# A change to a kernel

A Trainium2 kernel in Tile. Each change is traced through the code before it is run; then its result is given, and at the end why.

## The inputs

From the reference program:

~~~python
D_MODEL = 1024
BATCH = 1
SEQ = 1024
DEPTH = 2
GLA_HEADS = 4
GLA_DK = 64
GLA_DV = 128
GLA_GATE_RANK = 16
GLA_TAU = 16.0
GLA_CHUNK = 64
MLA_HEADS = 4
MLA_NOPE = 128
MLA_ROPE = 64
MLA_V = 128
MLA_Q_RANK = 256
MLA_KV_RANK = 128
ROPE_THETA = 10000.0
ATTN_BLOCK = 128
D_GLA = GLA_HEADS * GLA_DV
D_MLA = MLA_HEADS * MLA_V
D_MIX = D_GLA + D_MLA
D_FF = 4 * D_MODEL
N_MOD = 6
RMS_EPS = 1e-6
IN_SIZES = (GLA_HEADS * GLA_DK, GLA_HEADS * GLA_DK, D_GLA, D_GLA, GLA_GATE_RANK,
            MLA_Q_RANK, MLA_KV_RANK, MLA_ROPE)
D_IN = sum(IN_SIZES)
DEPTH_2 = 1
CHUNK = 64
EPS = 1e-6
D_MIX_2 = D_MODEL
HEAD_DIM = 64
A_WIDTH = 3 * D_MIX_2 // 8
A_HEADS = A_WIDTH // HEAD_DIM
A_BLOCK = 128
B_WIDTH = 3 * D_MIX_2 // 8
B_HEADS = B_WIDTH // HEAD_DIM
CONV_WIDTH = 4
LRU_C = 8.0
C_WIDTH = D_MIX_2 - A_WIDTH - B_WIDTH
C_GROUP_DIM = 16
C_GROUPS = C_WIDTH // C_GROUP_DIM
C_STATE = 64
OFF_A_U = 0
OFF_A_V = OFF_A_U + A_WIDTH
OFF_B_X = OFF_A_V + A_WIDTH
N_GROUPS = 4
TOP_K = 2
def setup_inputs(seed=0):
    out = dict(first_inputs(seed))
    for name, value in second_inputs(seed + 1).items():
        if name != "x":
            out[name + "_2"] = value
    return out
def setup_inputs(seed=0):
    import zlib
    import numpy as np
    out = dict(_drawn_inputs(seed))
    spreads = {}
    factors = {'gla_out_norm': 5.075,
     'q_a_norm': 8.0,
     'kv_a_norm': 7.131,
     'q_norm_nope': 8.0,
     'k_norm_nope': 8.0,
     'q_norm_rope': 8.0,
     'k_norm_rope': 8.0,
     'norm_mix_g_2': 4.18,
     'a_v_norm_g_2': 8.0,
     'a_spatial_b_2': 8.0,
     'b_conv_b_2': 4.822,
     'b_rg_b_2': 8.0,
     'b_ig_b_2': 8.0,
     'c_a_re_2': 8.0,
     'c_glu_b_2': 8.0,
     'mix_out_norm_g_2': 5.119,
     'norm_ffn_g_2': 4.619,
     'router_group_b_2': 7.712,
     'router_expert_b_2': 23.343,
     'final_norm_g_2': 8.302}
    for name, (base, spread) in spreads.items():
        noise = np.random.default_rng([zlib.crc32(name.encode()), seed]).standard_normal(out[name].shape)
        drawn = base * np.exp(spread * noise) if base else spread * noise
        out[name] = jnp.asarray(drawn.astype(out[name].dtype))
    for name, factor in factors.items():
        out[name] = (out[name] * factor).astype(out[name].dtype)
    return out
~~~

## The kernel

This version passes the check below. Parts that the changes do not touch are left out, as marked.

~~~python
import numpy as np
from contextlib import ExitStack
import concourse.bass as bass
import concourse.tile as tile
from concourse import mybir
F32 = mybir.dt.float32
F32R = mybir.dt.float32r
I32 = mybir.dt.int32
AF = mybir.ActivationFunctionType
OP = mybir.AluOpType
AX = mybir.AxisListType
PSUM = bass.MemoryType.PSUM
DRAM = bass.MemoryType.DRAM
D = 1024
S = 1024
HALF = 512
EPS = 1e-6
NT = 8
NA, NB_ = 2, 1
LAG1, LAG2 = 1, 3
GLA_LEVELS = (64, 32, 16, 8, 4, 2, 1)
def host_constants():
# ... lines 23 to 28 left out
        same = (p[:, None] // (2 * m)) == (p[None, :] // (2 * m))
# ... lines 30 to 41 left out
    c["k_freq"] = np.tile(inv, 4).astype(np.float32)[:, None]
    return c
class Base:
    def __init__(self, nc, tc, ctx, I):
        self.nc, self.tc, self.ctx, self.I = nc, tc, ctx, I
        e = ctx.enter_context
        self.cp = e(tc.tile_pool(name="cp", bufs=1))
        self.sb = e(tc.tile_pool(name="sb", bufs=1))
        self.pp = e(tc.tile_pool(name="pp", bufs=1, space=PSUM))
        self.dr = e(tc.tile_pool(name="dr", bufs=1, space=DRAM))
        self.cnt = {"X": 8, "Y": 8, "Z": 8, "M": 8, "e": 1, "t2": 4, "tg": 7, "a2": 4, "rl": 3, "bt": 4, "wr": 2, "wh": 2, "wl": 2}
        self.pcnt = {"ps": 4, "pS": 3, "pO": 1}
        self.R = ("X", "Y", "Z", "M")
        self.uid = 0
        self.tab, self.tab_ins = None, []
    def nm(self, s):
        self.uid += 1
        return f"{s}_{self.uid}"
    def pg(self, tag, shape=(128, 1024), dt=F32):
        return self.sb.tile(list(shape), dt, tag=tag, name=self.nm(tag), bufs=self.cnt[tag])
    def t2(self, tag="t2", shape=(128, 512), dt=F32):
        return self.pg(tag, shape, dt)
    def ps(self, tag="ps", shape=(128, 512), dt=F32):
        return self.pp.tile(list(shape), dt, tag=tag, name=self.nm(tag), bufs=self.pcnt[tag])
    def small(self, tag, shape, dt=F32, bufs=4):
        return self.sb.tile(list(shape), dt, tag=tag, name=self.nm(tag), bufs=bufs)
    def const(self, name, shape, dt=F32):
        return self.cp.tile(list(shape), dt, tag=name, name=name)
    def load_const(self, name, src, shape, dt=F32, eng=None):
        t = self.const(name, shape, dt)
        (eng or self.nc.scalar).dma_start(t, src)
        return t
    def mm(self, out, lhsT, rhs, start=True, stop=True):
        self.nc.tensor.matmul(out, lhsT, rhs, start=start, stop=stop)
    def mm3(self, out, terms):
        n = len(terms)
        for i, (wh, wl, xh, xl) in enumerate(terms):
            self.mm(out, wh, xh, start=(i == 0), stop=False)
            self.mm(out, wh, xl, start=False, stop=False)
            self.mm(out, wl, xh, start=False, stop=(i == n - 1))
    def table(self, name):
        with ExitStack() as st:
            for i in self.tab_ins:
                st.enter_context(self.tc.issue_after(i))
            self.tab = self.nc.scalar.preload_act_table_set(name).ins
        self.tab_ins = []
    def act(self, *a, **k):
        if self.tab is None:
            r = self.nc.scalar.activation(*a, **k)
            self.tab_ins = self.tab_ins[-7:] + [r.ins]
            return r
        with self.tc.issue_after(self.tab):
            r = self.nc.scalar.activation(*a, **k)
        self.tab_ins.append(r.ins)
        return r
    def split(self, src, hi, lo):
        self.nc.scalar.activation(hi, src, AF.Copy)
        self.nc.vector.tensor_sub(lo, src, hi)
    def wpage(self, pieces, a, b, eng=None):
        raw = self.pg("wr", (128, a, b))
        for sel, src in pieces:
            self.last_w = (eng or self.nc.sync).dma_start(sel(raw) if sel else raw, src)
        hi, lo = self.pg("wh", (128, a, b), F32R), self.pg("wl", (128, a, b), F32R)
        self.split(raw, hi, lo)
        return hi, lo
    def wcols(self, w, c0, n=128):
        k = w.shape[0] // 128
        return self.wpage([(None, w[:, c0:c0 + n].rearrange("(k p) c -> p k c", p=128))], k, n)
    def rinv(self, psum, n, out, u=None):
        nc = self.nc
        if u is not None:
            self.act(u, psum, AF.Ln, scale=1.0 / n, bias=self.eps)
            self.act(u, u, AF.Exp, scale=-0.5)
            nc.scalar.activation(out, u, AF.Square)
            nc.vector.scalar_tensor_tensor(out, psum, n * EPS, out, op0=OP.add, op1=OP.mult)
            nc.vector.tensor_scalar(out, out, -0.5 / n, 1.5, op0=OP.mult, op1=OP.add)
            nc.vector.tensor_mul(out, out, u)
            return
        self.act(out, psum, AF.Ln, scale=1.0 / n, bias=self.eps)
        self.act(out, out, AF.Exp, scale=-0.5)
    def setup_consts(self):
        nc = self.nc
        I = self.I
        self.ident = self.load_const("ident", I["k_ident"], (128, 128))
        self.ones = self.const("ones", (128, 128))
        nc.vector.memset(self.ones, 1.0)
        self.eps = self.const("eps", (128, 1))
        nc.vector.memset(self.eps, EPS)
        self.one = self.ones[:, 0:1]
    def sigmoid_(self, out, x):
        self.act(out, x, AF.Exp, scale=-1.0)
        self.act(out, out, AF.Ln, bias=self.one)
        self.act(out, out, AF.Exp, scale=-1.0)
class Block1(Base):
    def setup_block1(self):
# ... lines 137 to 139 left out
        for a in range(2):
            for r in range(2):
                rs = slice(64 * r, 64 * r + 64)
                nc.vector.memset(self.hmask[rs, a:a + 1], 1.0 if a == r else 0.0)
                nc.vector.memset(self.hbias[rs, a:a + 1], 0.0 if a == r else -1e4)
        self.xd = [self.dr.tile([128, 1024], F32, tag=f"xd{i}", name=f"xd{i}") for i in range(NT)]
        self.sgd = [self.dr.tile([128, 1024], F32, tag=f"sgd{i}", name=f"sgd{i}") for i in range(4)]
        self.god = [self.dr.tile([128, 1024], F32, tag=f"god{i}", name=f"god{i}") for i in range(4)]
        self.lc = [{"mod": self.const(f"mod{l}", (128, 48))} for l in range(2)]
    def load_block1(self):
        nc, I = self.nc, self.I
# ... lines 151 to 172 left out
    def cond(self):
        nc, I = self.nc, self.I
        c = self.const("c", (128, 8))
        nc.scalar.dma_start(c, I["c"][0].rearrange("(k p) -> p k", p=128))
        self.cnd = self.const("cnd", (128, 8))
        self.silu_ins = nc.scalar.activation(self.cnd, c, AF.Silu)
    def ada_bias(self, l):
        nc = self.nc
        br = self.t2("rl", (48, 128))
        nc.scalar.dma_start(br, self.I["b_ada"][l].rearrange("(k p) -> k p", p=128))
        p = self.ps("pO")
        nc.tensor.transpose(p[:, 0:48], br, self.ident[0:48, 0:48])
        nc.vector.tensor_copy(self.lc[l]["mod"], p[:, 0:48])
    def ada_steps(self, l, js, tags=("wr",)):
        nc, I = self.nc, self.I
        mod = self.lc[l]["mod"]
        for j in js:
            p = self.ps("pO")
            for q in range(2):
                c0 = j * 1024 + q * 512
                acc = self.t2("rl")
                for k4 in range(4):
                    raw = self.pg(tags[k4 % len(tags)], (128, 2, 512))
                    nc.sync.dma_start(raw, I["w_ada"][l, k4 * 256:k4 * 256 + 256, c0:c0 + 512].rearrange("(k p) c -> p k c", p=128))
                    for i in range(2):
                        kt = 2 * k4 + i
                        c = self.cnd[:, kt:kt + 1]
                        if kt == 0:
                            nc.vector.tensor_scalar_mul(acc, raw[:, i, :], c)
                        else:
                            nc.vector.scalar_tensor_tensor(acc, raw[:, i, :], c, acc, op0=OP.mult, op1=OP.add)
                    yield
                for i in range(4):
                    self.mm(p[:, 4 * q + i:4 * q + i + 1], acc[:, 128 * i:128 * i + 128], self.one)
            m = mod[:, 8 * j:8 * j + 8]
            nc.vector.scalar_tensor_tensor(m, p[:, 0:8], 1.0 if j in (1, 4) else 0.0, m, op0=OP.add, op1=OP.add)
    def modc(self, l, j, kt):
        return self.lc[l]["mod"][:, 8 * j + kt:8 * j + kt + 1]
    def load_x(self):
        nc, I = self.nc, self.I
        x = I["x"][0]
        self.x = [self.pg(self.R[0]) for _ in range(NT)]
        for hf in range(2):
            rows = []
            for i in range(4):
                r = self.pg(self.R[3])
                t = hf * 4 + i
                nc.scalar.dma_start(r, x[t * 128:t * 128 + 128, :])
                rows.append(r)
            for kt in range(NT):
                p = self.ps()
                for i in range(4):
                    nc.tensor.transpose(p[:, 128 * i:128 * i + 128], rows[i][:, kt * 128:kt * 128 + 128], self.ident)
                dst = self.x[kt][:, hf * HALF:hf * HALF + HALF]
                if kt % 2:
                    nc.vector.tensor_copy(dst, p)
                else:
                    nc.scalar.activation(dst, p, AF.Copy)
                self.x_done(kt, hf, False)
            self.norm_half(hf, *self.adaptive(0, 0))
        with self.tc.issue_after(self.last_lo.ins):
            for kt in range(NT):
                nc.gpsimd.dma_start(self.xd[kt], self.x[kt])
    def x_done(self, kt, hf, spill):
        nc = self.nc
        x = self.x[kt][:, hf * HALF:hf * HALF + HALF]
        if spill:
            nc.gpsimd.dma_start(self.xd[kt][:, hf * HALF:hf * HALF + HALF], x)
        if kt == 0:
            self.sq = [self.t2("bt")]
            nc.scalar.activation(self.sq[0], x, AF.Square)
            return
        sq = self.t2()
        nc.scalar.activation(sq, x, AF.Square)
        if kt < NT - 1:
            nc.vector.tensor_add(self.sq[0], self.sq[0], sq)
        else:
            self.sq.append(sq)
    def norm_half(self, hf, s1, sh):
        nc = self.nc
        hs = slice(hf * HALF, hf * HALF + HALF)
        p = self.ps("pO")
        for i, t in enumerate(self.sq):
            self.mm(p, self.ones, t, start=(i == 0), stop=(i == 1))
        r = self.t2()
        self.rinv(p, D, r)
        if hf == 0:
            self.h = [None, None]
        self.h[hf] = []
        for kt in range(NT):
            pg = self.pg(self.R[1 + hf], dt=F32R)
            hi, lo = pg[:, 0:HALF], pg[:, HALF:]
            a = self.t2()
            nc.vector.scalar_tensor_tensor(a, self.x[kt][:, hs], s1(kt), r, op0=OP.mult, op1=OP.mult)
            if sh is None:
                nc.scalar.activation(hi, a, AF.Copy)
                (nc.gpsimd if kt % 2 else nc.vector).tensor_sub(lo, a, hi)
            elif kt % 2:
                nc.scalar.activation(a, a, AF.Identity, bias=sh(kt))
                nc.scalar.activation(hi, a, AF.Copy)
                self.last_lo = nc.gpsimd.tensor_sub(lo, a, hi)
            else:
                nc.scalar.activation(hi, a, AF.Identity, bias=sh(kt))
                nc.vector.scalar_tensor_tensor(lo, a, sh(kt), hi, op0=OP.add, op1=OP.subtract)
            self.h[hf].append((hi, lo))
    def adaptive(self, l, j):
        return lambda kt: self.modc(l, j + 1, kt), lambda kt: self.modc(l, j, kt)
    def rope_tables(self):
        nc, I = self.nc, self.I
        Z = self.R[2]
        pi = self.pg(Z, dt=I32)
        nc.gpsimd.dma_start(pi, I["positions"].to_broadcast([128, 1024]))
        fr = self.load_const("freq", I["k_freq"], (128, 1), eng=nc.gpsimd)
        ang = self.pg(Z)
        nc.vector.tensor_copy(ang, pi)
        nc.vector.tensor_scalar_mul(ang, ang, fr)
        k = self.pg(Z)
        magic = 12582912.0
        nc.vector.tensor_scalar_mul(k, ang, float(np.float32(1.0 / (2 * np.pi))))
        nc.vector.tensor_scalar_add(k, k, magic)
        nc.vector.tensor_scalar_add(k, k, -magic)
        c1 = 6.28125
        c2 = float(np.float32(np.round((2 * np.pi - c1) * 2 ** 22) / 2 ** 22))
        c3 = float(np.float32(2 * np.pi - c1 - c2))
        self.two_pi = (c1, c2, c3)
        for c in self.two_pi:
            nc.vector.scalar_tensor_tensor(ang, k, -c, ang, op0=OP.mult, op1=OP.add)
        pic = float(np.float32(3.1415925))
        nc.vector.tensor_scalar(ang, ang, -pic, pic, op0=OP.max, op1=OP.min)
        sn = self.pg(Z)
        cs = self.pg(Z)
        hp = self.hp = self.const("hp", (128, 1))
        nc.vector.memset(hp, float(np.float32(np.pi / 2)))
        nc.scalar.activation(sn, ang, AF.Sin)
        nc.scalar.activation(k, ang, AF.Abs)
        last = nc.scalar.activation(cs, k, AF.Sin, scale=-1.0, bias=hp)
        self.snd = self.dr.tile([128, 1024], F32, tag="snd", name="snd")
        self.csd = self.dr.tile([128, 1024], F32, tag="csd", name="csd")
        nc.gpsimd.dma_start(self.snd, sn)
        nc.gpsimd.dma_start(self.csd, cs)
        with self.tc.issue_after(last.ins):
            with self.tc.issue_after(self.silu_ins.ins):
                nc.scalar.preload_act_table_set("natural_log_exp_and_others")
    def proj(self, page, hf, p, m=128):
        wh, wl = page
        self.mm3(p, [(wh[:, kt, :m], wl[:, kt, :m], *self.h[hf][kt]) for kt in range(NT)])
    def weave(self, *streams):
        streams = list(streams)
        while streams:
            for st in list(streams):
                for _ in range(st[1]):
                    if next(st[0], self) is self:
                        streams.remove(st)
                        break
    def mixer(self, l, side=None):
        nc, I = self.nc, self.I
        X, H0, H1, W = self.R
        lc = self.lc[l]
        w = I["w_in"][l]
        HS = [slice(0, HALF), slice(HALF, S)]
        def aside(n):
            if side is not None:
                for _ in range(n):
                    with self.tc.issue_after(self.last_w.ins):
                        next(side, None)
        wk = w.rearrange("(k p) c -> p k c", p=128)
        tga = [None, None]
        raw = [[None, None] for _ in range(3)]
        def low_units(hf):
            pa = self.wpage([(lambda r: r[:, :, 0:64], wk[:, :, 1936:2000]),
                             (lambda r: r[:, :, 64:80], wk[:, :, 1536:1552])], 8, 80)
            p = self.ps()
            self.proj(pa, hf, p[0:80, :], 80)
            tga[hf] = self.t2("tg")
            nc.scalar.activation(tga[hf][0:80, :], p[0:80, :], AF.Copy)
            yield
            for i, c0 in enumerate((1552, 1680, 1808)):
                page = self.wcols(w, c0)
                p = self.ps()
                self.proj(page, hf, p)
                raw[i][hf] = self.t2("tg")
                nc.vector.tensor_copy(raw[i][hf], p)
                aside(1)
                yield
        gq = [self.pg(X) for _ in range(2)]
        gk = [self.pg(X) for _ in range(2)]
        ready = set()
        def qk_units(T):
            for dst, c00, sc in ((gq, 0, 0.125), (gk, 256, 1.0)):
                page = self.wcols(w, c00 + 128 * T)
                for hf in range(2):
                    p = self.ps()
                    self.proj(page, hf, p)
                    nc.scalar.activation(dst[T][:, HS[hf]], p, AF.Copy, scale=sc)
                    aside(1)
                    yield
            ready.add(("qk", T))
# ... lines 370 to 389 left out
        def decays(hf):
            wg = self.t2("rl", (128, 256))
            nc.gpsimd.dma_start(wg[64:80], I["w_gate_up"][l])
            for T in range(2):
                p = self.ps("pS")
                self.mm(p, wg[64:80, 128 * T:128 * T + 128], tga[hf][64:80, :])
                z = self.t2()
                nc.scalar.activation(z, p, AF.Identity, bias=lc["bg"][:, T:T + 1])
                e = self.t2()
                nc.scalar.activation(e, z, AF.Abs)
                nc.scalar.activation(e, e, AF.Exp, scale=-1.0)
                nc.scalar.activation(e, e, AF.Ln, bias=self.one)
                nc.vector.scalar_tensor_tensor(e, z, 0.0, e, op0=OP.min, op1=OP.subtract)
                b = self.t2("bt")
                for c in range(4):
                    cc = slice(128 * c, 128 * c + 128)
                    nc.vector.tensor_tensor_scan(b[:, cc], self.ones, e[:, cc], 0.0, op0=OP.mult, op1=OP.add)
                bt[T][hf] = b
                yield
        wq = I["w_q_up"][l].rearrange("(k p) (h c) -> p k h c", p=128, c=192)
        def pe_units():
            ppe = self.wpage([(lambda r, k=k: r[:, k, :].rearrange("p (h c) -> p h c", c=64), wq[:, k, :, 128:192]) for k in range(2)], 2, 256)
            for hf in range(2):
# ... lines 413 to 415 left out
                for i in range(2):
                    cc = slice(128 * i, 128 * i + 128)
                    p = self.ps()
                    self.mm3(p, [(ppe[0][:, k, cc], ppe[1][:, k, cc], mqh[k][:, HS[hf]], mql[k][:, HS[hf]]) for k in range(2)])
# ... lines 420 to 422 left out
        def ropes():
            while "pe" not in ready:
                yield
            for hf in range(2):
                cs = self.t2("rl")
                sn = self.t2("rl")
                nc.gpsimd.dma_start(cs, self.csd[:, HS[hf]])
                nc.gpsimd.dma_start(sn, self.snd[:, HS[hf]])
                for page, gain in ((kpe, lc["kr"]), (qpe[0], lc["qr"]), (qpe[1], lc["qr"])):
                    t = page[:, HS[hf]]
# ... lines 433 to 438 left out
                    self.mm(p, self.rot, t)
                    nc.vector.tensor_mul(u, p, sn)
                    nc.gpsimd.tensor_mul(t, t, cs)
                    nc.gpsimd.tensor_add(t, t, u)
                    yield
        for _ in low_units(0):
# ... lines 445 to 449 left out
        def gv_units(hf):
            accs = [self.ps() for _ in range(4)]
            for k2 in range(4):
                wh, wl = self.wpage([(None, w[k2 * 256:k2 * 256 + 256, 512:1024].rearrange("(k p) c -> p k c", p=128))], 2, 512)
                for i in range(4):
                    ts = slice(i * 128, i * 128 + 128)
                    for j in range(2):
                        kt = 2 * k2 + j
# ... lines 458 to 467 left out
        def gva(t, head):
            return gv[t // 2][:, (t % 2) * 512 + 128 * head:(t % 2) * 512 + 128 * head + 128]
        state = [None, None]
        atts = {}
        def gla_in(hf, T):
# ... lines 473 to 478 left out
            for a in range(2):
                nc.vector.tensor_scalar_mul(qm[a], q, self.hmask[:, a:a + 1])
            att = atts[hf, T] = [self.t2("a2") for _ in range(2)]
            for a in range(2):
                p = self.ps("pS")
                for c in range(4):
                    cc = slice(128 * c, 128 * c + 128)
                    self.mm(p[:, cc], k[:, cc], qm[a][:, cc])
                nc.vector.tensor_mul(att[a].rearrange("p (c t) -> p c t", t=128), p.rearrange("p (c t) -> p c t", t=128),
                                     self.ident[:, None, :].to_broadcast([128, 4, 128]))
            yield
            for li, m in enumerate(GLA_LEVELS):
                P = self.t2("tg")
# ... lines 492 to 498 left out
                for a in range(2):
                    nc.scalar.activation(Rq[:, a, :].rearrange("p (n m) -> p n m", m=m), Pv[:, :, 1, :], AF.Exp, scale=1.0 / 16,
                                         bias=self.hbias[:, a:a + 1])
                nc.scalar.activation(Pv[:, :, 0, :], Pv[:, :, 0, :], AF.Exp, scale=1.0 / 16)
                eng = nc.gpsimd if li % 2 else nc.vector
                eng.tensor_mul(Rq.rearrange("p a (n m) -> p a n m", m=m), Rq.rearrange("p a (n m) -> p a n m", m=m),
# ... lines 505 to 509 left out
                for a in range(2):
                    dst = att[a].rearrange("p (c n u m) -> p c n u m", c=4, u=2, m=m)[:, :, :, 1, :]
                    src = p.rearrange("p (c a n m) -> p c a n m", c=4, a=2, m=m)[:, :, a, :, :]
                    msk = self.levels[:, li:li + 1, :].rearrange("p o (n m) -> p o n m", m=m).to_broadcast([128, 4, 64 // m, m])
                    nc.vector.copy_predicated(dst, msk, src)
                yield
        def gla_out(hf, T):
# ... lines 517 to 523 left out
            dec = self.small("dec", (128, 4), bufs=8)
            nc.scalar.activation(dec, b4[:, :, 127], AF.Exp, scale=1.0 / 16)
            kd = self.t2("tg")
            kd4 = kd.rearrange("p (c t) -> p c t", t=128)
            nc.vector.tensor_sub(kd4, b4[:, :, 127:128].to_broadcast([128, 4, 128]), b4)
            nc.scalar.activation(kd, kd, AF.Exp, scale=1.0 / 16)
            nc.gpsimd.tensor_mul(kd, kd, k)
            pkd = self.ps("pS")
# ... lines 532 to 536 left out
            for a in range(2):
                nc.scalar.activation(qd[a], b, AF.Exp, scale=1.0 / 16, bias=self.hbias[:, a:a + 1])
                nc.gpsimd.tensor_mul(qd[a], qd[a], q)
            yield
            for cp in range(2):
                po = self.ps("pS" if cp else "pO")
                for c in (2 * cp, 2 * cp + 1):
                    t = hf * 4 + c
                    cc = slice(128 * c, 128 * c + 128)
                    for a in range(2):
                        oc = slice(256 * a + 128 * (c % 2), 256 * a + 128 * (c % 2) + 128)
                        if t > 0:
                            self.mm(po[:, oc], state[T], qd[a][:, cc], start=True, stop=False)
# ... lines 550 to 567 left out
                for a in range(2):
                    t0 = hf * HALF + 256 * cp
                    nc.gpsimd.dma_start(self.god[2 * T + a][:, t0:t0 + 256], r[:, 256 * a:256 * a + 256])
                yield
        def go_units():
            for e in range(4):
                page = self.wcols(w, 1024 + 128 * e)
                for hf in range(2):
# ... lines 576 to 584 left out
                    yield
        scale = float(192 ** -0.5)
        mh, ml = [None] * 8, [None] * 8
        live = [True]
        def gla_steps():
            yield from chain(*(f(hf, T) for f, hf, T in (
                (gla_in, 0, 0), (gla_in, 0, 1), (gla_out, 0, 0), (gla_in, 1, 0), (gla_out, 0, 1), (gla_in, 1, 1),
                (gla_out, 1, 0), (gla_out, 1, 1))))
            live[0] = False
        def gla_gate(head, hf):
            if hf == 0:
                mh[head], ml[head] = self.pg(X, dt=F32R), self.pg(X, dt=F32R)
            o, sg = self.t2("rl"), self.t2("rl")
            nc.gpsimd.dma_start(o, self.god[head][:, HS[hf]])
            nc.gpsimd.dma_start(sg, self.sgd[head][:, HS[hf]])
            nc.gpsimd.tensor_mul(o, o, sg)
            self.split(o, mh[head][:, HS[hf]], ml[head][:, HS[hf]])
        def mla_steps():
# ... lines 603 to 607 left out
            for t in range(8):
                ts = slice(128 * t, 128 * t + 128)
                p = self.ps()
                self.mm3(p, [(mkh[:, ts], mkl[:, ts], kvh[:, :, 128:256], kvl[:, :, 128:256])])
# ... lines 612 to 614 left out
            def mva(t, head):
                return mv[t // 2][:, (t % 2) * 512 + 128 * head:(t % 2) * 512 + 128 * head + 128]
            ups = {}
            def mla_up(head):
# ... lines 619 to 621 left out
                for hf in range(2):
                    for dst, gain, terms in (
                        (qn, lc["qn"], [(pqn[0][:, k, 128 * head:128 * head + 128], pqn[1][:, k, 128 * head:128 * head + 128],
                                         mqh[k][:, HS[hf]], mql[k][:, HS[hf]]) for k in range(2)]),
# ... lines 626 to 633 left out
                        self.rinv(pss, 128, r, sq)
                        nc.vector.scalar_tensor_tensor(dst[:, HS[hf]], p, gain, r, op0=OP.mult, op1=OP.mult)
                        yield
            yield from mla_up(0)
            coming = None
            outs = {}
            def attn_a(head, qb):
                qn, kn = ups[head]
                hb = slice(64 * (head % 2), 64 * (head % 2) + 64)
                qp = qpe[head // 2]
                qs = slice(128 * qb, 128 * qb + 128)
                nk = (qb + 1) * 128
                st = self.small("st", (128, 8), bufs=6)
                nb = (nk + 511) // 512
                banks, prs = [], []
                for bi in range(nb):
                    n = min(512, nk - 512 * bi)
                    ks = slice(512 * bi, 512 * bi + n)
                    p = self.ps("ps" if live[0] else "pS")
                    self.mm(p[:, :n], qn[:, qs], kn[:, ks], start=True, stop=False)
# ... lines 654 to 658 left out
                if nb == 2:
                    nc.vector.tensor_tensor(st[:, 0:1], st[:, 0:1], st[:, 1:2], op=OP.max)
                nc.vector.tensor_scalar_mul(st[:, 2:3], st[:, 0:1], -scale)
                for bi, (p, n) in enumerate(banks):
                    pr = self.t2("t2" if live[0] else "tg")
                    nc.scalar.activation(pr[:, :n], p[:, :n], AF.Exp, scale=scale, bias=st[:, 2:3], accum_out=st[:, 3 + bi:4 + bi])
                    prs.append((pr, n))
                if nb == 2:
# ... lines 667 to 669 left out
            def attn_b(head, qb, state_):
# ... lines 671 to 673 left out
                out, on = outs[head]
                oc = slice(128 * (qb % 4), 128 * (qb % 4) + 128)
                for bi, (pr, n) in enumerate(prs):
                    pt = self.ps()
# ... lines 678 to 684 left out
                    for j in range(n // 128):
                        kb = 4 * bi + j
                        self.mm(out[:, oc], pts[:, 128 * j:128 * j + 128], mva(kb, head), start=(kb == 0), stop=(kb == qb))
                nc.scalar.activation(on[:, oc], out[:, oc], AF.Copy, scale=st[:, 5:6])
                if qb % 4 == 3:
                    hf = qb // 4
# ... lines 691 to 721 left out
        for hf in range(2):
# ... lines 723 to 731 left out
    def mlp(self, l, following, side=None):
        nc, I = self.nc, self.I
        A = self.R[3]
        HS = [slice(0, HALF), slice(HALF, S)]
        wu, wd = I["w_mlp_up"][l], I["w_mlp_down"][l]
        NC = 16
        acts = {}
        def aside(n):
            if side is not None:
                for _ in range(n):
                    with self.tc.issue_after(self.last_w.ins):
                        next(side, None)
        def up(c, hfs):
# ... lines 745 to 747 left out
            for j in range(2):
# ... lines 749 to 757 left out
                aside(1)
        def down(c, hfs, last=False):
            ah, al = acts[c][:2], acts[c][2:]
            for q in range(2):
                wh, wl = self.wpage([(None, wd[256 * c:256 * c + 256, 512 * q:512 * q + 512].rearrange("(k p) c -> p k c", p=128))], 2, 512)
                for hf in hfs:
                    for i in range(4):
                        ct = 4 * q + i
                        cc = slice(128 * i, 128 * i + 128)
                        p = self.ps()
                        self.mm3(p, [(wh[:, j, cc], wl[:, j, cc], ah[j][:, HS[hf]], al[j][:, HS[hf]]) for j in range(2)])
                        nc.vector.scalar_tensor_tensor(self.x[ct][:, HS[hf]], p, self.modc(l, 5, ct), self.x[ct][:, HS[hf]],
                                                       op0=OP.mult, op1=OP.add)
                        if last:
                            self.x_done(ct, hf, True)
                aside(1)
        for hf in range(2):
# ... lines 775 to 780 left out
        for hf in range(2):
# ... lines 782 to 784 left out
def host_constants2():
    c = {}
    p = np.arange(128)
    c["k_e16"] = np.tile(np.eye(16, dtype=np.float32), (2, 1))
    return c
class Block2(Block1):
    def setup_block2(self):
        nc, I = self.nc, self.I
# ... lines 793 to 809 left out
        for n in ("xr", "xi", "yr", "yi", "pc", "ps"):
            dd[n] = self.dr.tile([128, 8, 128], F32, tag="s5" + n, name="s5" + n)
        dd["k"] = self.dr.tile([16, 16, 240], F32, tag="s5k", name="s5k")
        dd["m"] = self.dr.tile([128, 16, 128], F32, tag="s5m", name="s5m")
    def norm2(self):
        return lambda kt: self.c2["nm"][:, kt:kt + 1], None
    def s5_prep(self):
        nc, I = self.nc, self.I
        V, G, ACT = nc.vector, nc.gpsimd, nc.scalar
        dq = nc.gpsimd
        W = self.t2("tg", (128, 64, 8))
        n_ = [0]
        def new(k=1):
            r = W[:, n_[0]:n_[0] + k, :]
            n_[0] += k
            return r[:, 0, :] if k == 1 else r
        are, aim, dt = new(), new(), new()
# ... lines 827 to 831 left out
        u, v, w = new(), new(), new()
        def exp_tanh(dst, src, scale, tmp, tmp2):
            self.act(tmp, src, AF.Tanh, scale=scale)
            V.tensor_scalar(tmp2, tmp, -1.0, 1.0, op0=OP.mult, op1=OP.add)
            V.reciprocal(tmp2, tmp2)
            V.scalar_tensor_tensor(dst, tmp, 1.0, tmp2, op0=OP.add, op1=OP.mult)
        exp_tanh(dt, dt, 1.0 / 16, u, v)
        for _ in range(3):
            V.tensor_mul(dt, dt, dt)
        al, be = new(), new()
# ... lines 842 to 858 left out
        V.memset(pi[:, 0, :], 0.0)
        self.act(pi[:, 1, :], be, AF.Sin)
        ACT.activation(u, be, AF.Abs)
        self.act(pr[:, 1, :], u, AF.Sin, scale=-1.0, bias=self.hp)
        def cmul_steps(dr, di, ar, ai, br, bi, tmp, eng):
            eng.tensor_mul(dr, ar, br)
            eng.tensor_mul(tmp, ai, bi)
            yield
            eng.tensor_sub(dr, dr, tmp)
            eng.tensor_mul(di, ar, bi)
            yield
            eng.tensor_mul(tmp, ai, br)
            eng.tensor_add(di, di, tmp)
            yield
        def cmul(*a):
            for _ in cmul_steps(*a):
                pass
        X = new(8)
# ... lines 877 to 919 left out
        for i in range(2):
            for th in range(2):
                nc.tensor.transpose(p[:, 256 * i + 128 * th:256 * i + 128 * th + 128], cv[:, i, th], self.ident)
            for a in range(2):
                rs = slice(64 * a, 64 * a + 64)
                V.tensor_copy(ct[rs, i], p[rs, 256 * i:256 * i + 256].rearrange("p (t a c) -> p a t c", a=2, c=16)[:, a])
        yield
# ... lines 927 to 935 left out
        for th in range(2):
# ... lines 937 to 940 left out
            yield from cmul_steps(xr, xi, ar, ai, br, bi, t1, G)
            for src, nme in ((xr, "xr"), (xi, "xi")):
                p = self.ps("pO")
                for T in range(4):
                    nc.tensor.transpose(p[:, 128 * T:128 * T + 128], src[:, T].rearrange("p s c -> p (s c)"), self.ident)
                o = self.t2("bt", (128, 4, 128))
                ACT.activation(o.rearrange("p t c -> p (t c)"), p, AF.Copy)
# ... lines 948 to 973 left out
        for th in range(2):
# ... lines 975 to 979 left out
            for a in range(2):
                dst = self.s5d["k"].rearrange("(t a) c j -> a c t j", a=2)[a, :, 4 * th:4 * th + 4, :]
                dq.dma_start(dst[:, :, 0:112], zz[16 * a:16 * a + 16])
                dq.dma_start(dst[:, :, 112:240], kt[16 * a:16 * a + 16])
        yield
        kd = self.s5d["k"].rearrange("g c j -> c g j")
# ... lines 986 to 1013 left out
    def s5_x(self, w):
# ... lines 1015 to 1017 left out
        for gi in range(2):
            page = self.wcols(w, 1536 + 128 * gi)
            for hf in range(2):
                p = self.ps()
                self.proj(page, hf, p)
                nc.scalar.activation(raw[gi][:, HALF * hf:HALF * hf + HALF], p, AF.Copy)
        for gi in range(2):
            for q in range(2):
                p = self.ps("pS")
                for j in range(4):
                    src = raw[gi].rearrange("p (k s) -> p s k", s=8)[:, 4 * q + j, :]
                    nc.tensor.transpose(p[:, 128 * j:128 * j + 128], src, self.ident)
                for j in range(4):
# ... lines 1031 to 1037 left out
    def s5(self, xt, th):
        nc, I = self.nc, self.I
        V, G, ACT = nc.vector, nc.gpsimd, nc.scalar
        dq = nc.gpsimd
        T0 = 4 * th
        def load(nme, tag):
            t = self.t2(tag, (128, 4, 128))
            dq.dma_start(t, self.s5d[nme][:, T0:T0 + 4, :])
            return t
# ... lines 1047 to 1064 left out
        vr, vi, t1, t2 = (self.t2("tg") for _ in range(4))
# ... lines 1066 to 1071 left out
        wr, wi = self.t2("tg"), self.t2("tg")
        for T in range(4):
            cc = slice(128 * T, 128 * T + 128)
            R = self.c2["R"][:, T0 + T:T0 + T + 1].to_broadcast([128, 128])
# ... lines 1076 to 1082 left out
        t1, t2 = self.t2("tg"), self.t2("tg")
# ... lines 1084 to 1090 left out
        M = self.pg(self.R[0], (128, 8, 128))
# ... lines 1092 to 1103 left out
    def s5_gelu(self, ytm):
        nc = self.nc
        V, ACT = nc.vector, nc.scalar
# ... lines 1107 to 1122 left out
        nc, I = self.nc, self.I
# ... lines 1124 to 1126 left out
        for hf in range(2):
# ... lines 1128 to 1137 left out
    def lru_prep(self):
        nc = self.nc
        V, ACT = nc.vector, nc.scalar
        lam = self.c2["lam"]
        W = self.const("c2lw", (128, 4, 3))
# ... lines 1143 to 1145 left out
        self.act(s, s, AF.Sigmoid, scale=-1.0)
# ... lines 1147 to 1160 left out
        nc, I = self.nc, self.I
# ... lines 1162 to 1186 left out
    def lru_gates(self, bx, gt):
        nc = self.nc
        V, G, ACT = nc.vector, nc.gpsimd, nc.scalar
# ... lines 1190 to 1215 left out
    def lru_scan(self, bx, rt):
        nc = self.nc
        V, G, ACT = nc.vector, nc.gpsimd, nc.scalar
# ... lines 1219 to 1234 left out
    def sgu_sum(self, vt, hf):
        ss = self.ps("pO")
        for j in range(3):
            sq = self.t2()
            self.nc.scalar.activation(sq, vt[j][:, HALF * hf:HALF * hf + HALF], AF.Square)
            self.mm(ss, self.ones, sq, start=(j == 0), stop=(j == 2))
        return ss
    def sgu(self, vt, hf):
        nc = self.nc
        V, G, ACT = nc.vector, nc.gpsimd, nc.scalar
        hs = slice(HALF * hf, HALF * hf + HALF)
# ... lines 1246 to 1271 left out
        hs = slice(HALF * hf, HALF * hf + HALF)
# ... lines 1273 to 1284 left out
    def mixer2(self):
        nc, I = self.nc, self.I
        V, G, ACT = nc.vector, nc.gpsimd, nc.scalar
        A, B, C, W = self.R
        w = I["w_in_2"][0]
        HS = [slice(0, HALF), slice(HALF, S)]
        GELU, LNEXP = "gelu_apprx_tanh_and_others", "natural_log_exp_and_others"
        def proj3(dst, c0, act, fn, hfs=(0, 1)):
            for j in range(3):
                page = self.wcols(w, c0 + 128 * j)
                for hf in hfs:
                    p = self.ps()
                    self.proj(page, hf, p)
                    act(dst[j][:, HS[hf]], p, fn)
# ... lines 1299 to 1319 left out
        for hf in range(2):
# ... lines 1321 to 1324 left out
        for hf in range(2):
# ... lines 1326 to 1338 left out
        for hf in range(2):
# ... lines 1340 to 1347 left out
CAP = (3, 3, 2, 2, 2, 2) + (1,) * 10
NB = sum(CAP)
NOV = 10
NBLK = NB + NOV
BASE = tuple(int(v) for v in np.cumsum((0,) + CAP[:-1]))
ORDER = (0, 6, 2, 7, 8, 3, 9, 10, 4, 11, 12, 5, 13, 14, 15, 1)
def host_constants3():
    c = {}
    p = np.arange(128)
    c["k_before"] = (p[:, None] < p[None, :]).astype(np.float32)
    e = np.arange(16)
    row = np.concatenate([(e[None, :] < e[:, None]).astype(np.float32).ravel(),
                          np.array(CAP, np.float32) * 128, np.array(BASE, np.float32) * 128,
                          np.arange(128, dtype=np.float32), (np.arange(8)[:, None] * 128 + 0 * np.arange(1)[None]).ravel().astype(np.float32),
                          np.array([4, 3, 2, 1], np.float32)])
    c["k_route"] = row.astype(np.float32)[None, :]
    return c
NROUTE = 256 + 16 + 16 + 128 + 8 + 4
class Block3(Block2):
    def setup_block3(self):
        nc, I = self.nc, self.I
        g = nc.gpsimd
        self.hnd = self.dr.tile([1024, 1024], F32, tag="hnd", name="hnd")
        self.ysd = self.dr.tile([NBLK * 128, 1024], F32, tag="ysd", name="ysd")
        self.ovd = self.dr.tile([128, NOV], I32, tag="ovd", name="ovd")
        z = self.pg("e")
        nc.gpsimd.memset(z, 0.0)
        for j in range(NB, NBLK):
            g.dma_start(self.ysd[128 * j:128 * j + 128, :], z)
    def moe_load(self):
        nc, I = self.nc, self.I
# ... lines 1379 to 1382 left out
        self.before = pack[:, 0:128]
# ... lines 1384 to 1393 left out
        wr = self.wrt = pack[:, 160:320].rearrange("p (k e) -> p k e", e=20)
# ... lines 1395 to 1399 left out
    def rt_part(self, a, n):
        return self.rt[:, a:a + n]
    def moe_begin(self):
        g = self.nc.gpsimd
        self.xt = [self.pg(self.R[3]) for _ in range(NT)]
        self.ss = self.small("r_ss", (128, 8, 2), bufs=1)
        self.rstd = self.small("r_r", (128, 8), bufs=1)
        self.gain = self.t2("tg"), self.t2("tg")
        for q in range(2):
            g.dma_start(self.gain[q], self.I["norm_ffn_g_2"][:, 512 * q:512 * q + 512].to_broadcast([128, 512]))
        self.lt = self.ps("pO", (128, 8, 20))
    def moe_half(self, hf):
        nc, I = self.nc, self.I
        V, ACT = nc.vector, nc.scalar
        hs = slice(HALF * hf, HALF * hf + HALF)
# ... lines 1415 to 1441 left out
    def moe_route(self):
        nc, I = self.nc, self.I
        V, G, ACT = nc.vector, nc.gpsimd, nc.scalar
        A, B, C, W = self.R
# ... lines 1446 to 1461 left out
        L = sm("L", (128, 8, 20))
        V.tensor_mul(L, self.lt, self.rstd[:, :, None].to_broadcast([128, 8, 20]))
        V.tensor_add(L, L, self.rb[:, None, :].to_broadcast([128, 8, 20]))
        w4 = self.rt_part(424, 4)
        def first(dst, v, m, tmp, tm):
            V.reduce_max(m, v, axis=AX.X)
            V.tensor_tensor(tmp, v, m[:, :, None].to_broadcast([128, 8, 4]), op=OP.is_equal)
            V.tensor_mul(tmp, tmp, w4[:, None, :].to_broadcast([128, 8, 4]))
            V.reduce_max(tm, tmp, axis=AX.X)
            V.tensor_tensor(dst, tmp, tm[:, :, None].to_broadcast([128, 8, 4]), op=OP.is_equal)
# ... lines 1472 to 1499 left out
        E = [sm("E0", n16), sm("E1", n16)]
# ... lines 1501 to 1503 left out
        H = sm("H", n16)
# ... lines 1505 to 1535 left out
        for dst, c0 in ((cap, 256), (base, 272)):
# ... lines 1537 to 1570 left out
        self.slot = []
# ... lines 1572 to 1595 left out
    def rinv_small(self, s, out, u):
        nc = self.nc
        V, ACT = nc.vector, nc.scalar
        V.tensor_scalar(s, s, 1.0 / D, EPS, op0=OP.mult, op1=OP.add)
        self.act(u, s, AF.Ln)
        self.act(u, u, AF.Exp, scale=-0.5)
        V.tensor_mul(out, u, u)
        V.tensor_mul(out, out, s)
        V.tensor_scalar(out, out, -0.5, 1.5, op0=OP.mult, op1=OP.add)
        V.tensor_mul(out, out, u)
    def gather_x(self, idx):
# ... lines 1607 to 1618 left out
        return hi, lo
    def weight(self, src):
        nc = self.nc
        raw = self.pg(self.R[1], (128, 2, 512))
        nc.sync.dma_start(raw, src.rearrange("o (k p) c -> p (o k) c", p=128))
        hi, lo = self.pg(self.R[0], (128, 2, 512), F32R), self.pg(self.R[0], (128, 2, 512), F32R)
        self.split(raw, hi, lo)
        return hi, lo
    def gate_up(self, ev, xs):
        nc, I = self.nc, self.I
# ... lines 1629 to 1641 left out
        hs = []
# ... lines 1643 to 1648 left out
    def turn(self, hs):
        nc = self.nc
        ht = []
        for h in hs:
            p = self.ps("pO")
            for j in range(4):
                nc.tensor.transpose(p[:, 128 * j:128 * j + 128], h[:, 128 * j:128 * j + 128], self.ident)
            hi, lo = self.t2("tg", dt=F32R), self.t2("tg", dt=F32R)
            self.split(p, hi, lo)
            ht.append((hi, lo))
        return ht
    def down(self, ev, ht, store):
        nc, I = self.nc, self.I
# ... lines 1662 to 1678 left out
        nc, I = self.nc, self.I
        def gather(r):
            return [self.gather_x(self.tok[:, BASE[r] + b:BASE[r] + b + 1]) for b in range(CAP[r])]
        def store(r):
            def f(b, q, o):
                r0 = 128 * (BASE[r] + b)
                (nc.sync if r == ORDER[-1] else nc.gpsimd).dma_start(self.ysd[r0:r0 + 128, 512 * q:512 * q + 512], o)
            return f
# ... lines 1687 to 1700 left out
    def moe_overflow(self):
        nc = self.nc
        n = nc.values_load(self.nov[0:1, 0:1], min_val=0, max_val=NOV)
        with self.tc.For_i(0, n, 1) as i:
            ev = nc.sync.value_load(self.ovi[0:1, bass.ds(i, 1)], min_val=0, max_val=15)
            idx = self.small("oidx", (128, 1), I32, 1)
            nc.sync.dma_start(idx, self.ovd[:, bass.ds(i, 1)])
            hs = self.gate_up(ev, [self.gather_x(idx)])
            self.down(ev, self.turn(hs), lambda b, q, o: nc.sync.dma_start(
                self.ysd[bass.ds(i * 128 + NB * 128, 128), 512 * q:512 * q + 512], o))
    def moe_combine(self, out):
        nc, I = self.nc, self.I
        V, G, ACT = nc.vector, nc.gpsimd, nc.scalar
# ... lines 1714 to 1738 left out
    def run(self, out):
        self.block1()
        self.mixer2()
        self.moe_route()
        self.moe_experts()
        self.moe_overflow()
        self.moe_combine(out)
# ... lines 1746 to 1751 left out
        for _ in self.ada_steps(0, (0, 1), (self.R[1], self.R[1], self.R[1], self.R[2])):
# ... lines 1753 to 1762 left out
    def side1(self):
        self.table("silu_and_others")
        yield from self.s5_prep()
        self.table("sigmoid_and_others")
        self.lru_prep()
        self.table("natural_log_exp_and_others")
        yield
        yield from self.mixer2_load()
        yield from self.moe_load()
def kernel(**inputs):
# ... lines 1773 to 1778 left out
    I = {n: nc.dram_tensor(n, a.shape, mybir.dt.from_np(a.dtype), kind="ExternalInput").ap() for n, a in arrays.items()}
    out = nc.dram_tensor("out_0_dram", (1, S, D), F32, kind="ExternalOutput").ap()
# ... lines 1781 to 1786 left out
~~~

## The check

Each version is built for the chip and then run in the instruction-level simulator with its race detector on. The run must end, and the outputs must be finite and agree with the reference within bounds. A version can fail by a data race, a semaphore race, a deadlock, NaN or inf, wrong values, a read of memory that it has not written, or a refusal by the build. The simulator fills memory that was never written with NaN and refuses most reads of bytes that still belong to an earlier tile. Tile gives a tile its slot at its first write; tiles of one tag take their slots in the order in which the code first writes them, while other ready work may be reordered; a deadlock over slots is found when the kernel is built.

## Change 1, to the kernel above

~~~diff
--- before.py
+++ after.py
@@ -217,7 +217,7 @@
             for i in range(4):
                 r = self.pg(self.R[3])
                 t = hf * 4 + i
-                nc.scalar.dma_start(r, x[t * 128:t * 128 + 128, :])
+                (nc.sync if hf else nc.scalar).dma_start(r, x[t * 128:t * 128 + 128, :])
                 rows.append(r)
             for kt in range(NT):
                 p = self.ps()
@@ -233,6 +233,9 @@
         with self.tc.issue_after(self.last_lo.ins):
             for kt in range(NT):
                 nc.gpsimd.dma_start(self.xd[kt], self.x[kt])
+            for dst, src in zip((self.snd, self.csd), self.rope_sc):
+                for i in range(2):
+                    nc.gpsimd.dma_start(dst[:, HALF * i:HALF * i + HALF], src[i])
     def x_done(self, kt, hf, spill):
         nc = self.nc
         x = self.x[kt][:, hf * HALF:hf * HALF + HALF]
@@ -299,17 +302,19 @@
             nc.vector.scalar_tensor_tensor(ang, k, -c, ang, op0=OP.mult, op1=OP.add)
         pic = float(np.float32(3.1415925))
         nc.vector.tensor_scalar(ang, ang, -pic, pic, op0=OP.max, op1=OP.min)
-        sn = self.pg(Z)
-        cs = self.pg(Z)
+        sn = [self.t2("a2") for _ in range(2)]
+        cs = [self.t2("a2") for _ in range(2)]
+        hs = [slice(0, HALF), slice(HALF, S)]
         hp = self.hp = self.const("hp", (128, 1))
         nc.vector.memset(hp, float(np.float32(np.pi / 2)))
-        nc.scalar.activation(sn, ang, AF.Sin)
+        for i in range(2):
+            nc.scalar.activation(sn[i], ang[:, hs[i]], AF.Sin)
         nc.scalar.activation(k, ang, AF.Abs)
-        last = nc.scalar.activation(cs, k, AF.Sin, scale=-1.0, bias=hp)
+        for i in range(2):
+            last = nc.scalar.activation(cs[i], k[:, hs[i]], AF.Sin, scale=-1.0, bias=hp)
         self.snd = self.dr.tile([128, 1024], F32, tag="snd", name="snd")
         self.csd = self.dr.tile([128, 1024], F32, tag="csd", name="csd")
-        nc.gpsimd.dma_start(self.snd, sn)
-        nc.gpsimd.dma_start(self.csd, cs)
+        self.rope_sc = sn, cs
         with self.tc.issue_after(last.ins):
             with self.tc.issue_after(self.silu_ins.ins):
                 nc.scalar.preload_act_table_set("natural_log_exp_and_others")
~~~

### Trace

1. The hunks, in order.
- `load_x`, row loads: for `hf == 1` the four `x` row loads move from the scalar queue to the sync queue. Tag M, [128,1024] F32.
- `load_x`, tail: inside `issue_after(self.last_lo.ins)`, four gpsimd DMAs write halves of `snd` and `csd` from `self.rope_sc`.
- `rope_tables`, tiles: `sn` and `cs` change from one Z page each to two [128,512] tiles each, tag `a2`; `hs` is new.
- `rope_tables`, compute: each Sin activation is split into two 512-column activations; `last` is now the second cosine half.
- `rope_tables`, stores: the two gpsimd stores are removed and `self.rope_sc = sn, cs` is kept instead.

2. Row loads. `r = self.pg(self.R[3])` uses tag M with 8 slots. Trips are hf=0, i=0..3 (t=0..3, scalar) and hf=1, i=0..3 (t=4..7, sync). That makes 8 tiles, the same as before. The last slice is `x[896:1024, :]`, within 1024 rows. Could a transpose read a row before it lands? `nc.tensor.transpose(p[...], rows[i][...], self.ident)` reads the same tile that the DMA writes, so Tile places the wait on that DMA whichever queue issued it. The Trainium skill's DMA page says that the SP and ACT queues run on the same 16 engines and that the completion semaphore, not the queue, is the ordering. `x` is an external input that nothing writes, so no other order was carried by the scalar queue.

3. Could the sync queue be held by something waiting on these rows? Sync carries the `ada_steps` raw loads (tags Y, Y, Y, Z) and the later weight loads. The conditioning loads are consumed by vector work with `cnd`, which does not read `x`. Later `wr` pages are consumed by projections that come after the norms in the code. The row loads need only M slots. No sync predecessor depends on rows 4..7, so this closes.

4. Split Sin. The writes are `nc.scalar.activation(sn[i], ang[:, hs[i]], AF.Sin)` with columns 0:512 and 512:1024, which cover all 1024. `cs[i]` reads `k[:, hs[i]]` after `nc.scalar.activation(k, ang, AF.Abs)` has written all of `k`. Each output is 512 wide and each input slice is 512 wide. The bias `hp` is [128,1] and set by memset before. The argument is `pi/2 - |ang|`, the same formula as before, so the values are the same.

5. Could the table preload overtake a Sin? `issue_after(last.ins)` holds the preload behind cosine half 1 only. The four `a2` tiles are first written in code order: `sn[0]`, `sn[1]`, `cs[0]`, `cs[1]`. The last of them therefore follows the other three, and the preload follows all four. The Abs lies before the cosines by the data in `k`. This is closed by the tag order.

6. Slots of `a2`. `self.cnt` gives `"a2": 4`, and `t2` gives 128x512 F32, 2 KiB per partition. The printed `gla_in` uses the same shape: `[self.t2("a2") for _ in range(2)]`. Four rope tiles fill the four slots exactly, with no new space. The fifth `a2` tile is the first `att` of `gla_in(0, 0)`, which needs one of the four rope tiles released. The release depends on that tile's store, now at the end of `load_x`.

7. Can that be a cycle? The stores are queued behind `last_lo`. For hf=1 the last assignment is at kt=7: `self.last_lo = nc.gpsimd.tensor_sub(lo, a, hi)`. Its inputs are `a` (tag t2) and `hi` (a Z page), and `a` is made with `r` from the sums over x; the chain uses tags X, M, bt, t2, Y, Z, ps, pO and none uses `a2`. So `last_lo` can be reached without any `a2` release, the stores follow, and then `att` gets its slots. With 4 rope tiles in 4 slots nothing inside `rope_tables` waits for the stores either.

8. Z pages. Before, rope used pi, ang, k, sn and cs: 5 pages. Now it uses pi, ang and k: 3. `norm_half(1)` takes 8 pages of Z, the whole tag, so these three must be freed first. pi ends with the copy to `ang`, ang with Abs and k with cosine half 1, all in vector or scalar work independent of `last_lo`. Had `sn` and `cs` stayed in Z with the delayed store, `norm_half(1)` would have waited on a store behind its own `last_lo`. The move to `a2` removes exactly that loop.

9. Do readers see whole tables? `ropes` loads `self.csd[:, HS[hf]]` and `self.snd[:, HS[hf]]` on gpsimd. The skill says that two DMAs on one queue are not ordered, so a semaphore is needed. `snd` and `csd` are pool tiles from `self.dr`, whose accesses Tile tracks, and the stores are traced in `load_x`, before `mixer`, so a read-after-write wait arises. The store halves `dst[:, 0:512]` and `dst[:, 512:1024]` equal the two HS halves and cover every byte. `zip` pairs snd with sn and csd with cs.

10. Is `rope_sc` set before `load_x` uses it? The calls are in the left-out lines of `block1`. The printed code points to rope first: it ends by preloading `natural_log_exp_and_others`, the set of the Ln and Exp that `norm_half` runs in `load_x`, and it takes Z pages that `norm_half(1)` fills completely. The reverse order would fail with a missing attribute, but no printed line indicates it. Other `a2` uses in left-out setup lines cannot be checked.

11. New operand legality. The gpsimd stores go SBUF to DRAM in plain F32, which is allowed. Sources start at partition 0 with 128 partitions. The neighbours on gpsimd are the eight `xd` stores, which touch different DRAM tiles. Between store and source, the ACT writes of `sn` and `cs` are ordered by the tracked tile dependency.

12. Weighing. The riskiest new access is the late read of the four `a2` tiles by the stores behind `last_lo`. It is closed by four slots for four tiles, by `gla_in` being traced later, and by `last_lo` needing no `a2` slot. The remaining doubt is the hidden call order in `block1` and unseen `a2` users. The forecast is that the version passes.

Verdict before the run: it passes the check (chance of passing: 88 in 100).

### Result

The version passed the check.

## Why change 1 passed

A near version deadlocked:

~~~text
DeadlockException: Deadlock detected!
Tile Z_110_475 (needed by I-478, InstActivation from kernel.py::277) is waiting for a slot of tag 'Z' of pool 'sb' (bufs=8); all of that tag's slots are held by Z_100_447, Z_102_453, Z_104_458, Z_106_464, Z_108_469, Z_4_119, Z_5_120, Z_98_442.
Tile wh_170_787 (needed by I-789, InstActivation from kernel.py::98) is waiting for a slot of tag 'wh' of pool 'sb' (bufs=2); all of that tag's slots are held by wh_154_693, wh_162_741.
Tile wr_186_876 (needed by I-877, InstDMACopy from kernel.py::196) is waiting for a slot of tag 'wr' of pool 'sb' (bufs=2); all of that tag's slots are held by wr_169_785, wr_181_843.
[cut]
~~~

From that version to this one:

~~~diff
--- before.py
+++ after.py
@@ -235,5 +235,6 @@
                 nc.gpsimd.dma_start(self.xd[kt], self.x[kt])
             for dst, src in zip((self.snd, self.csd), self.rope_sc):
-                nc.gpsimd.dma_start(dst, src)
+                for i in range(2):
+                    nc.gpsimd.dma_start(dst[:, HALF * i:HALF * i + HALF], src[i])
     def x_done(self, kt, hf, spill):
         nc = self.nc
@@ -302,11 +303,14 @@
         pic = float(np.float32(3.1415925))
         nc.vector.tensor_scalar(ang, ang, -pic, pic, op0=OP.max, op1=OP.min)
-        sn = self.pg(Z)
-        cs = self.pg(Z)
+        sn = [self.t2("a2") for _ in range(2)]
+        cs = [self.t2("a2") for _ in range(2)]
+        hs = [slice(0, HALF), slice(HALF, S)]
         hp = self.hp = self.const("hp", (128, 1))
         nc.vector.memset(hp, float(np.float32(np.pi / 2)))
-        nc.scalar.activation(sn, ang, AF.Sin)
+        for i in range(2):
+            nc.scalar.activation(sn[i], ang[:, hs[i]], AF.Sin)
         nc.scalar.activation(k, ang, AF.Abs)
-        last = nc.scalar.activation(cs, k, AF.Sin, scale=-1.0, bias=hp)
+        for i in range(2):
+            last = nc.scalar.activation(cs[i], k[:, hs[i]], AF.Sin, scale=-1.0, bias=hp)
         self.snd = self.dr.tile([128, 1024], F32, tag="snd", name="snd")
         self.csd = self.dr.tile([128, 1024], F32, tag="csd", name="csd")
~~~

The riskiest place is the late store: `issue_after(self.last_lo.ins)` keeps the reads of sine and cosine behind the final `tensor_sub` of `norm_half(1)`, so the source tiles stay occupied that long. They are now `self.t2("a2")`, four tiles in the four `a2` slots, and no printed line on the way to `last_lo` takes that tag.

`norm_half(1)` draws its eight pages from `self.R[2]`, tag Z, which has eight slots. The near version kept `sn` and `cs` as `self.pg(Z)` pages. Its message lists eight holders: `Z_4_119` and `Z_5_120`, plus six from `Z_98_442` to `Z_108_469`. By creation order (`pi`, `ang`, `k`, `sn`, `cs`) the first two are very likely `sn` and `cs`. The other six match kt = 0 to 5, and `Z_110_475`, awaited by an InstActivation, matches kt = 6. `last_lo` is set last at kt = 7, so the stores that would free two pages wait for an instruction that needs those pages. The `wh` and `wr` entries are likely work blocked behind this.

The deciding rule comes from the code and the message: a page whose release follows `last_lo` must not share a tag that `last_lo` needs in full. Tile's tracking of the `snd` and `csd` tiles orders their later loads.

On a chip. No chip run of this version is shown, and a pass in the simulator leaves that open.

The trace in hindsight. The forecast was right. Step 8 decided it, with step 7: it named the very loop the near version hit, two pages left in Z with a store behind `last_lo`. Recounted, Z needs 8 slots for `norm_half(1)`, rope now takes 3 Z pages instead of 5, and 4 `a2` tiles fill 4 slots.

No step's finding is proved false, but two steps are incomplete. Step 7's tag list omits `rl`, which `ada_steps` uses for the `mod` columns read there; `rl` is not `a2`, so its finding stands.

Step 10's call order was inferred, since `block1` is left out; the pass settles it, because `rope_sc` must exist before `load_x` reads it. Unseen `a2` users (steps 10 and 12) caused no deadlock. Step 3 also rested on unprinted queue order; the pass shows no cycle there. Its sentence that later `wr` pages are consumed by projections is too narrow: `ada_steps` takes `wr` by default, and `wr_186_876` in the message is awaited by an InstDMACopy at line 196, which is its raw load. Those pages feed vector work that reads no `x` rows, so the finding of step 3 stands.

To carry over. When a store is delayed behind an instruction, check that its source tiles do not occupy slots of a tag which the work leading to that instruction needs for other tiles. Here eight norm pages needed all eight Z slots.
